# A change to a kernel

A Trainium2 kernel in Tile for eight cores. Each change is traced through the code before it is run; then its result is given, and at the end why.

## The reference

~~~python
import math
import jax, jax.numpy as jnp
from jax import lax
import numpy as np
D_MODEL = 1024
BATCH = 1
SEQ = 1024
DEPTH = 2
N_MIXERS = 2
N_META = 16
POOL_WINDOWS = (2, 4, 8, 16)
N_POOL_GROUPS = len(POOL_WINDOWS)
POOL_GC = D_MODEL // N_POOL_GROUPS
HEAD_DIM = 64
N_HEADS = D_MODEL // (2 * HEAD_DIM)
V_DIM = 2 * HEAD_DIM
Q_BLOCK = 128
N_BUCKETS = 32
MAX_DISTANCE = 128
D_FF = ((8 * D_MODEL + 3 * 256 - 1) // (3 * 256)) * 256
N_POOL_LAYERS = (DEPTH + 1) // 2
N_ATTN_LAYERS = DEPTH // 2
RMS_EPS = 1e-6
NEG_INF = -1e30
kernel_name = "hybrid_pool_diffattn_swiglu"
def rms_norm(x, g):
    xf = x.astype(jnp.float32)
    y = xf * lax.rsqrt(jnp.mean(xf * xf, axis=-1, keepdims=True) + RMS_EPS)
    return (y * g.astype(jnp.float32)).astype(x.dtype)
def pool_mixer(h, w_groups, scale):
    B, L, D = h.shape
    hf = h.astype(jnp.float32)
    c0 = jnp.concatenate([jnp.zeros((B, 1, D), jnp.float32), jnp.cumsum(hf, axis=1)], axis=1)
    t = jnp.arange(L)
    outs = []
    for g, w in enumerate(POOL_WINDOWS):
        sl = slice(g * POOL_GC, (g + 1) * POOL_GC)
        cg = c0[:, :, sl]
        lead = jnp.concatenate([jnp.zeros((B, w - 1, POOL_GC), jnp.float32), cg[:, : L + 1 - w]], axis=1)
        cnt = jnp.minimum(t + 1, w).astype(jnp.float32)[None, :, None]
        pooled = (cg[:, 1:] - lead) / cnt - hf[:, :, sl]
        outs.append(pooled.astype(h.dtype) @ w_groups[g])
    return jnp.concatenate(outs, axis=-1) * scale
def t5_causal_bucket(rel):
    n = jnp.maximum(rel, 0)
    max_exact = N_BUCKETS // 2
    nf = jnp.maximum(n, max_exact).astype(jnp.float32)
    large = max_exact + (jnp.log(nf / max_exact) / math.log(MAX_DISTANCE / max_exact)
                         * (N_BUCKETS - max_exact)).astype(jnp.int32)
    large = jnp.minimum(large, N_BUCKETS - 1)
    return jnp.where(n < max_exact, n, large)
def diff_attention(h, w_qkv, w_o, lq1, lk1, lq2, lk2, subln_g, rel_bias, lambda_init):
    B, L, D = h.shape
    Lp = ((L + Q_BLOCK - 1) // Q_BLOCK) * Q_BLOCK
    pad = ((0, 0), (0, Lp - L), (0, 0))
    qkv = h @ w_qkv
    q, k, v = jnp.split(qkv, 3, axis=-1)
    q = jnp.pad(q, pad).reshape(B, Lp, N_HEADS, 2, HEAD_DIM).transpose(0, 2, 3, 1, 4)
    k = jnp.pad(k, pad).reshape(B, Lp, N_HEADS, 2, HEAD_DIM).transpose(0, 2, 3, 1, 4)
    v = jnp.pad(v, pad).reshape(B, Lp, N_HEADS, V_DIM).transpose(0, 2, 1, 3).astype(jnp.float32)
    lam = (jnp.exp(jnp.sum(lq1.astype(jnp.float32) * lk1.astype(jnp.float32)))
           - jnp.exp(jnp.sum(lq2.astype(jnp.float32) * lk2.astype(jnp.float32))) + lambda_init)
    scale = 1.0 / math.sqrt(HEAD_DIM)
    kpos = jnp.arange(Lp)
    def block(i):
        q0 = i * Q_BLOCK
        qb = lax.dynamic_slice_in_dim(q, q0, Q_BLOCK, axis=3)
        rel = (q0 + jnp.arange(Q_BLOCK))[:, None] - kpos[None, :]
        bias = rel_bias[t5_causal_bucket(rel)].astype(jnp.float32).transpose(2, 0, 1)
        s = jnp.einsum('bhmqd,bhmkd->bhmqk', qb, k).astype(jnp.float32) * scale + bias[None, :, None]
        s = jnp.where(rel >= 0, s, NEG_INF)
        p = jax.nn.softmax(s, axis=-1)
        a = p[:, :, 0] - lam * p[:, :, 1]
        return jnp.einsum('bhqk,bhkv->bhqv', a, v)
    o = lax.map(block, jnp.arange(Lp // Q_BLOCK))
    o = o.transpose(1, 0, 3, 2, 4).reshape(B, Lp, N_HEADS, V_DIM)[:, :L]
    o = rms_norm(o, subln_g) * (1.0 - lambda_init)
    return o.reshape(B, L, D).astype(h.dtype) @ w_o
def swiglu(h, w_gate, w_up, w_down):
    return (jax.nn.silu(h @ w_gate) * (h @ w_up)) @ w_down
def setup_float32(seed: int = 0) -> dict:
    key = jax.random.key(0)
    ks = jax.random.split(key, 20)
    f32 = jnp.float32
    nrm = lambda k, s, sc: jax.random.normal(k, s, f32) * sc
    D, F = D_MODEL, D_FF
    return {
        "x": nrm(ks[0], (BATCH, SEQ, D), 1.0),
        "meta_tokens": nrm(ks[1], (N_META, D), 1.0),
        "rel_bias": nrm(ks[2], (N_BUCKETS, N_HEADS), 0.5),
        "mix_norm_g": 1.0 + nrm(ks[3], (DEPTH, D), 0.05),
        "ffn_norm_g": 1.0 + nrm(ks[4], (DEPTH, D), 0.05),
        "pool_w": nrm(ks[5], (N_POOL_LAYERS, N_POOL_GROUPS, POOL_GC, POOL_GC), POOL_GC ** -0.5),
        "pool_scale": 1.0 + nrm(ks[6], (N_POOL_LAYERS, D), 0.1),
        "attn_w_qkv": nrm(ks[7], (N_ATTN_LAYERS, D, 3 * D), D ** -0.5),
        "attn_w_o": nrm(ks[8], (N_ATTN_LAYERS, D, D), D ** -0.5),
        "lambda_q1": nrm(ks[9], (N_ATTN_LAYERS, HEAD_DIM), 0.1),
        "lambda_k1": nrm(ks[10], (N_ATTN_LAYERS, HEAD_DIM), 0.1),
        "lambda_q2": nrm(ks[11], (N_ATTN_LAYERS, HEAD_DIM), 0.1),
        "lambda_k2": nrm(ks[12], (N_ATTN_LAYERS, HEAD_DIM), 0.1),
        "subln_g": 1.0 + nrm(ks[13], (N_ATTN_LAYERS, V_DIM), 0.05),
        "ffn_w_gate": nrm(ks[14], (DEPTH, D, F), D ** -0.5),
        "ffn_w_up": nrm(ks[15], (DEPTH, D, F), D ** -0.5),
        "ffn_w_down": nrm(ks[16], (DEPTH, F, D), F ** -0.5),
        "final_norm_g": 1.0 + nrm(ks[17], (D,), 0.05),
    }
def reference_float32(x, meta_tokens, rel_bias, mix_norm_g, ffn_norm_g, pool_w, pool_scale,
              attn_w_qkv, attn_w_o, lambda_q1, lambda_k1, lambda_q2, lambda_k2, subln_g,
              ffn_w_gate, ffn_w_up, ffn_w_down, final_norm_g):
    B = x.shape[0]
    meta = jnp.broadcast_to(meta_tokens.astype(x.dtype)[None], (B, N_META, D_MODEL))
    h = jnp.concatenate([meta, x], axis=1)
    for i in range(DEPTH):
        hn = rms_norm(h, mix_norm_g[i])
        j = i // N_MIXERS
        if i % N_MIXERS == 0:
            h = h + pool_mixer(hn, pool_w[j], pool_scale[j])
        else:
            lambda_init = 0.8 - 0.6 * math.exp(-0.3 * i)
            h = h + diff_attention(hn, attn_w_qkv[j], attn_w_o[j], lambda_q1[j], lambda_k1[j],
                                   lambda_q2[j], lambda_k2[j], subln_g[j], rel_bias, lambda_init)
        h = h + swiglu(rms_norm(h, ffn_norm_g[i]), ffn_w_gate[i], ffn_w_up[i], ffn_w_down[i])
    h = rms_norm(h, final_norm_g)
    return h[:, N_META:]
_drawn_inputs = setup_float32
def setup_float32(seed=0):
    import zlib
    import numpy as np
    out = dict(_drawn_inputs(seed))
    spreads = {}
    factors = {}
    for name, (base, spread) in spreads.items():
        noise = np.random.default_rng([zlib.crc32(name.encode()), seed]).standard_normal(out[name].shape)
        drawn = base * np.exp(spread * noise) if base else spread * noise
        out[name] = __import__('jax').numpy.asarray(drawn.astype(out[name].dtype))
    for name, factor in factors.items():
        out[name] = (out[name] * factor).astype(out[name].dtype)
    return out
def setup_inputs():
    return {k: jnp.asarray(v).astype(jnp.bfloat16) for k, v in setup_float32(0).items()}
def reference(**inputs):
    out = reference_float32(**{k: v.astype(jnp.float32) for k, v in inputs.items()})
    return jax.tree.map(lambda v: v.astype(jnp.bfloat16), out)
~~~

## The kernel

This version passes the check below. Parts that the changes do not touch are left out, as marked.

~~~python
import math
from contextlib import ExitStack
import ml_dtypes
import numpy as np
import concourse.bass as bass
from concourse import mybir
from concourse.libnrt import ArmIdentity
from concourse.replica_groups import get_dma_mask_from_physical
BF = mybir.dt.bfloat16
F32 = mybir.dt.float32
A = mybir.AluOpType
AF = mybir.ActivationFunctionType
X = mybir.AxisListType.X
POOL = mybir.EngineType.Pool
GROUP = [list(range(8))]
WINDOWS = (2, 4, 8, 16)
D, FH, KT = 1024, 1408, 8
NF = FH // 128
EPS = 1e-6
LN_EXP = "natural_log_exp_and_others"
LAMBDA_INIT = 0.8 - 0.6 * math.exp(-0.3)
def input_shard_spec():
    return {}
def _bf(a):
    return np.ascontiguousarray(a).astype(ml_dtypes.bfloat16)
def _band_main():
    m = np.zeros((128, 5, 128), np.float32)
    k = np.arange(128)[:, None]
    n = np.arange(128)[None, :]
    for w, win in enumerate(WINDOWS):
        d = n - k
        m[:, w, :] = np.where((d >= 0) & (d < win), 1.0 / win, 0.0) - (d == 0)
    m[:, 4, :] = np.eye(128)
    return _bf(m.reshape(128, 640))
def _band_halo():
    out = np.zeros((8, 48, 5, 260), np.float32)
    for r in range(8):
        for half, owner in ((0, r), (1, r ^ 1)):
            base = half * 130
            halo = {}
            if owner == 0:
                for j in range(16):
                    halo[j - 16] = 32 + j
            else:
                for j in range(16):
                    halo[j - 16] = half * 16 + j
# ... lines 47 to 56 left out
            for c in range(2):
                out[r, 32 + 2 * owner + c, 4, base + 128 + c] = 1.0
    return _bf(out.reshape(8, 48, 1300))
def _bucket(rel):
    n = np.maximum(rel, 0)
    nf = np.maximum(n, 16).astype(np.float32)
    large = 16 + (np.log(nf / np.float32(16)) / np.float32(math.log(8.0)) * np.float32(16)).astype(np.int32)
    return np.where(n < 16, n, np.minimum(large, 31))
def _bias_onehot():
    m = np.zeros((33, 512), np.float32)
    for z in range(512):
        rel = 319 - z
        if rel < 0:
            m[32, z] = -1e30
        else:
            m[_bucket(np.array(rel)), z] += 1.0
            m[31, z] -= 1.0
    return _bf(m)
def _pieces(lo, hi):
    while lo < hi:
        e = min(hi, (lo // 512 + 1) * 512)
        yield lo, e
        lo = e
def kernel(tc, ins, outs):
# ... lines 81 to 85 left out
    class Ordered:
        def __init__(self, eng):
            self._eng = eng
        def __getattr__(self, name):
            fn = getattr(self._eng, name)
            def call(*a, **k):
                return tc.keep_in_program_order(fn(*a, **k))
            return call
    VE, AC, GP, SP = Ordered(nc.vector), Ordered(nc.scalar), Ordered(nc.gpsimd), Ordered(nc.sync)
    def mm(*a, **k):
        return tc.keep_in_program_order(nc.tensor.matmul(*a, **k))
    def act_set(name):
        tc.keep_in_program_order(nc.scalar.preload_act_table_set(name))
    def touch(dst, src):
        GP.tensor_copy(dst, src)
    nc.scalar.preload_act_table_set(LN_EXP)
    pid = nc.sync.partition_id()
    half = pid % 2
# ... lines 104 to 114 left out
    dram = es.enter_context(tc.tile_pool(name="dramp", bufs=1, space=bass.MemoryType.DRAM))
    hall = shared.tile([128, KT, 1040], BF, name="hall")
    recv = shared.tile([128, KT, 130], BF, name="recv")
    rall = shared.tile([128, 1040], F32, name="rall")
    oall = [shared.tile([128, 8, 64], BF, name=f"oall{h}") for h in range(2)]
    p0 = tc.sbuf_pool(name="p0", bufs=1)
    P0 = p0.__enter__()
    xo = P0.tile([128, D], BF, name="xo")
    xp = P0.tile([128, D], BF, name="xp")
    xh = P0.tile([128, D], BF, name="xh")
    wz = const.tile([128, 512], BF, name="wz")
    GP.memset(wz[:], 0.0)
    VE.memset(xh[:], 0.0)
    band = const.tile([128, 5, 128], BF, name="band")
    halo = P0.tile([128, 5, 260], BF, name="halo")
    VE.memset(halo[:], 0.0)
    gv = const.tile([41, 128], BF, name="gv")
    pw = P0.tile([128, 4, 2, 256], BF, name="pw")
# ... lines 133 to 146 left out
    def wtile(name, shape, tag):
        return wpool.tile(shape, BF, name=name, tag=tag)
    CH = ((0, 256), (256, 640), (640, 1024), (1024, 1408))
# ... lines 150 to 163 left out
    relb = const.tile([33, 1], BF, name="relb")
    VE.memset(relb[:], 1.0)
    SP.dma_start(out=relb[0:32, :], in_=ins["rel_bias"][:, bass.ds(pid, 1)])
    anti = const.tile([128, 128], BF, name="anti")
    SP.dma_start(out=anti[:], in_=anti_d[:, :])
    oh = const.tile([33, 512], BF, name="oh")
    SP.dma_start(out=oh[:], in_=oh_d[:, :])
    lam4 = const.tile([128, 4, 64], BF, name="lam4")
    for i, nme in enumerate(("lambda_q1", "lambda_k1", "lambda_q2", "lambda_k2")):
        SP.dma_start(out=lam4[:, i, :], in_=bass.AP(ins[nme], 0, [[0, 128], [1, 64]]))
    gfin = const.tile([128, 512], BF, name="gfin")
    SP.dma_start(out=wo, in_=ins["attn_w_o"][0].rearrange("(k p) f -> p k f", p=128))
    ones = const.tile([128, 128], BF, name="ones")
    VE.memset(ones[:], 1.0)
    ident2 = const.tile([128, 128], BF, name="ident2")
    epsc = const.tile([128, 1], F32, name="epsc")
    VE.memset(epsc[:], EPS)
    lnh = const.tile([128, 1], F32, name="lnh")
    VE.memset(lnh[:], math.log(0.5))
    gT = const.tile([128, 41], F32, name="gT")
    def fold(t):
        for w in (4, 2, 1):
            VE.tensor_tensor(t[:, 0:w, :], t[:, 0:w, :], t[:, w:2 * w, :], A.add)
    def rstd_of(out, ss, n, bias=0.0):
        AC.activation(out, ss, AF.Ln, scale=1.0 / n, bias=epsc[:])
        AC.activation(out, out, AF.Exp, scale=-0.5, bias=bias)
    h1 = const.tile([128, KT, 260], BF, name="h1")
    h2 = const.tile([128, KT, 130], BF, name="h2")
    rs3 = const.tile([128, 2, 64], F32, name="rs3")
    neglam = const.tile([128, 1], F32, name="neglam")
    tb = const.tile([128, 320], BF, name="tb")
    gsub = const.tile([128, 1], F32, name="gsub")
    ps0 = tc.psum_pool(name="ps0", bufs=8)
    PS = ps0.__enter__()
    def bank(name="bk"):
        return PS.tile([128, 512], F32, name=name, tag="bk")
    pwm = bank("pwm")
    for i in range(9):
        mm(pwm[:], wz[:, 0:128], wz[:], start=True, stop=True, skip_group_check=True)
    ss = P0.tile([128, 3], F32, name="ss")
    junk = P0.tile([128, D], BF, name="junk")
    sq = const.tile([128, KT, 260], BF, name="sq")
# ... lines 206 to 209 left out
    rs = P0.tile([128, 3], F32, name="rs")
    rstd_of(rs[:], ss[:], D)
    scaled = {}
    for j, (nm, np_, bw, width) in enumerate((("o", 128, band, 128), ("p", 128, band, 128), ("h", 128, halo, 260))):
        sb = P0.tile([np_, 4, width], BF, name="sb" + nm)
        VE.tensor_scalar(sb[:], bw[:, 0:4, :], rs[0:np_, j:j + 1], None, A.mult)
        scaled[nm] = sb
    xT = P0.tile([128, KT, 260], BF, name="xT")
    pl = P0.tile([128, KT, 260], BF, name="pl")
    def mix(m, w, dst):
        c = slice(128 * m, 128 * m + 128)
        p = bank()
        mm(p[:, 0:128], xo[:, c], scaled["o"][:, w, :], start=True, stop=False, skip_group_check=True)
        mm(p[:, 130:258], xp[:, c], scaled["p"][:, w, :], start=False, stop=False, skip_group_check=True)
        mm(p[:, 0:260], xh[:, c], scaled["h"][:, w, :], start=False, stop=True, skip_group_check=True)
        if m < 3:
            VE.tensor_scalar(dst[:, m, :], p[:, 0:260], gT[:, m:m + 1], None, A.mult)
        else:
            AC.activation(dst[:, m, :], p[:, 0:260], AF.Copy, scale=gT[:, m:m + 1])
    banks = [bank() for _ in range(KT)]
    for src, c0 in ((xo, 0), (xp, 130)):
        for m in range(KT):
# ... lines 232 to 235 left out
    pt = PS.tile([128, 1024], BF, name="ptb", tag="bk")
    tc.keep_in_program_order(nc.tensor.transpose(pt[:, 0:41], gv[:, :], ident[0:41, 0:41]))
    VE.tensor_copy(gT[:], pt[:, 0:41])
    VE.tensor_scalar(gsub[:], gT[:, 40:41], 1.0 - LAMBDA_INIT, None, A.mult)
    VE.tensor_scalar(ident2[:], ident, 2.0, None, A.mult)
    ssq = bank("ssq")
    P1p = None
    hg = const.tile([128, KT, 260], BF, name="hg")
    def poolw(m):
        g, mm_ = m // 2, m % 2
        p = bank()
        for k in range(2):
            mm(p[:, 0:260], pw[:, g, k, 128 * mm_:128 * mm_ + 128], pl[:, 2 * g + k, :], start=(k == 0), stop=(k == 1))
        VE.scalar_tensor_tensor(h1[:, m, :], p[:, 0:260], gT[:, 32 + m:33 + m], xT[:, m, :], A.mult, A.add)
        if m in (2, 5, 7):
            VE.tensor_scalar(hg[:, m, :], h1[:, m, :], gT[:, 16 + m:17 + m], None, A.mult)
        else:
            AC.activation(hg[:, m, :], h1[:, m, :], AF.Copy, scale=gT[:, 16 + m:17 + m])
        GP.tensor_tensor(sq[:, m, :], h1[:, m, :], h1[:, m, :], A.mult)
    for step in ("m0", "m1", "m2", "m3", "m4", "m5", "w0", "w1", "m6", "m7", "w2", "w3", "w4", "w5", "w6", "w7"):
        m = int(step[1])
        if step[0] == "m":
            mix(m, m // 2, pl)
        else:
            poolw(m)
    p0.__exit__(None, None, None)
    P1p = tc.sbuf_pool(name="p1", bufs=1, reuse_waits="tile")
    P1 = P1p.__enter__()
    rst = P1.tile([128, 260], F32, name="rst")
    act = P1.tile([128, NF, 260], BF, name="act")
    def gated(f, pg, pu):
        gs = P1.tile([128, 260], F32, name="gs", bufs=2)
        us = P1.tile([128, 260], F32, name="us", bufs=2)
        VE.tensor_tensor(gs[:], pg[:, 0:260], rst[:], A.mult)
        VE.tensor_tensor(us[:], pu[:, 0:260], rst[:], A.mult)
        th = P1.tile([128, 260], F32, name="th", bufs=2)
        AC.activation(th[:], gs[:], AF.Tanh, scale=0.5)
        a1 = P1.tile([128, 260], F32, name="a1", bufs=2)
        VE.scalar_tensor_tensor(a1[:], th[:], 1.0, gs[:], A.add, A.mult)
        VE.tensor_tensor(act[:, f, :], a1[:], us[:], A.mult)
    prev = None
    for f in range(NF):
        pg, pu = bank("pg"), bank("pu")
        for t, p in ((g0, pg), (u0, pu)):
            for k in range(KT):
                mm(p[:, 0:260], t[:, k, 128 * f:128 * f + 128], hg[:, k, :], start=(k == 0), stop=(k == KT - 1))
            if f == 1 and t is g0:
                fold(sq)
                mm(ssq[:, 0:260], ones[:], sq[:, 0, :], start=True, stop=True)
                rstd_of(rst[:], ssq[:, 0:260], D)
                act_set("exp_and_others")
        if f:
            gated(f - 1, *prev)
        prev = (pg, pu)
    gated(NF - 1, *prev)
    bl = bank("bl")
    mm(bl[0:1, :], relb[:], oh[:], start=True, stop=True)
    brow = const.tile([1, 512], BF, name="brow")
    VE.tensor_copy(brow[:], bl[0:1, :])
    bdr = dram.tile([1, 512], BF, name="bdr")
# ... lines 296 to 299 left out
    lp = const.tile([128, 2, 64], F32, name="lp")
    VE.tensor_tensor(lp[:, 0, :], lam4[:, 0, :], lam4[:, 1, :], A.mult)
    VE.tensor_tensor(lp[:, 1, :], lam4[:, 2, :], lam4[:, 3, :], A.mult)
    ls = const.tile([128, 2], F32, name="ls")
# ... lines 304 to 306 left out
    VE.tensor_scalar(neglam[:], neglam[:], -LAMBDA_INIT, None, A.add)
    act_set(LN_EXP)
    part = P1.tile([128, KT, 130], BF, name="part")
    own = P1.tile([128, KT, 130], F32, name="own")
    sq2 = sq[:, :, 0:130]
    h2g = P1.tile([128, KT, 130], BF, name="h2g")
    rst2 = const.tile([128, 130], F32, name="rst2")
    PIECES = ((0, 2), (2, 4), (4, 6), (6, 7), (7, 8))
    NP = len(PIECES)
    with tc.collective(replica_groups=GROUP, shared_outs=[hall[:], recv[:], rall[:], oall[0][:], oall[1][:]], sems=2 * NP + 7) as cc:
        def down(m):
            p = bank()
            for f in range(NF):
                mm(p[:, 0:260], d0[:, f, 128 * m:128 * m + 128], act[:, f, :], start=(f == 0), stop=(f == NF - 1))
            AC.activation(part[:, m, :], p[:, 130:260], AF.Copy, scale=0.5)
            VE.scalar_tensor_tensor(own[:, m, :], p[:, 0:130], 0.5, h1[:, m, 0:130], A.mult, A.add)
        def pair_send(js):
            for arm in tc.SwitchCoreId([POOL], n=128):
                pa = pa_of[arm.logical ^ 1]
                for j in js:
                    a, b = PIECES[j]
                    cc.remote_dma(recv[:, a:b, :], part[:, a:b, :], remote_sem=cc.sems[j], pid=pa.pnc, routing_id=pa.rid, dma_engine_mask=0xFFFF)
            for j in js:
                a, b = PIECES[j]
                cc.wait_inc(cc.sems[j], 16, acquire=[recv[:, a:b, :]])
        def residual(j):
            a, b = PIECES[j]
            VE.tensor_tensor(h2[:, a:b, :], own[:, a:b, :], recv[:, a:b, :], A.add)
            AC.activation(sq2[:, a:b, :], h2[:, a:b, :], AF.Square)
            for m in range(a, b):
                VE.tensor_scalar(h2g[:, m, :], h2[:, m, :], gT[:, 8 + m:9 + m], None, A.mult)
        def gather(j):
            a, b = PIECES[j]
            inc = cc.remote_dma_broadcast_einops(hall[:, a:b, :].rearrange("p k (r f) -> p k r f", r=8), h2g[:, a:b, :], remote_sem=cc.sems[NP + j], repeat="R p k f -> S p k R f")
            cc.wait_inc(cc.sems[NP + j], inc, acquire=[hall[:, a:b, :]])
# ... lines 342 to 355 left out
        for j in (2, 3, 4):
            gather(j)
        P1p.__exit__(None, None, None)
        ps0.__exit__(None, None, None)
        P2p = tc.sbuf_pool(name="p2", bufs=1, reuse_waits="tile")
        P2 = P2p.__enter__()
        qT = P2.tile([128, 1024], BF, name="qT")
        kT = P2.tile([128, 1040], BF, name="kT")
        v = P2.tile([128, 8, 128], BF, name="v")
        hm = P2.tile([128, KT, 16], BF, name="hm")
        vE = P2.tile([128, 4, 128], BF, name="vE")
        vL = P2.tile([128, 128], BF, name="vL")
        rcol = P2.tile([128, 9], F32, name="rcol")
        prs = wtile("prs", [128, 6, 1152], "wC")
        for i in range(6):
            GP.memset(prs[:, i, :], 0.0)
        psa = tc.psum_pool(name="psa", bufs=1, reuse_waits="tile")
        PA = psa.__enter__()
        pkt = PA.tile([128, 1024], F32, name="s", bufs=2)
        pqt = PA.tile([128, 1024], F32, name="s", bufs=2)
        pk = [pqt[:, 0:512], pkt[:, 0:512]]
        pq = [pqt[:, 512:1024], pkt[:, 512:1024]]
        pv = [PA.tile([128, 4, 128], F32, name="pt", bufs=2) for i in range(2)]
        pm = PA.tile([128, 4, 128], F32, name="po", bufs=2)[:].rearrange("p a b -> p (a b)")
        px = PA.tile([128, 4, 128], F32, name="po", bufs=2)[:].rearrange("p a b -> p (a b)")
        ra = rall[:].rearrange("p (r f) -> p r f", r=8)
        def qk(k, i, t, c):
            ha = hall[:, k, :].rearrange("p (r f) -> p r f", r=8)
            mm(t[i], wqkv[:, k, c:c + 128], ha[:, 4 * i:4 * i + 4, 0:128], start=(k == 0), stop=(k == KT - 1))
        def vv(k):
            ha = hall[:, k, :].rearrange("p (r f) -> p r f", r=8)
            for r in range(8):
                mm(pv[r // 4][:, r % 4, :], ha[:, r, 0:128], wqkv[:, k, 256:384], start=(k == 0 and r % 4 == 0), stop=(k == KT - 1), skip_group_check=True)
        def qkv(k):
            for t, c in ((pk, 128), (pq, 0)):
                for i in (1, 0):
                    qk(k, i, t, c)
            vv(k)
# ... lines 394 to 401 left out
        rj = P2.tile([128, 128], F32, name="rj")
# ... lines 403 to 405 left out
        def pad_q(a, b):
            for mp in range(2):
                VE.tensor_copy(qz[64 * mp:64 * mp + 64, mp, a:b], qT[64 * mp:64 * mp + 64, a:b])
# ... lines 409 to 422 left out
        def scaled_evac(src, dst, i, sc):
            VE.scalar_tensor_tensor(dst[:, 512 * i:512 * i + 512].rearrange("p (r f) -> p r f", r=4), src[i].rearrange("p (r f) -> p r f", r=4), sc, ra[:, 4 * i:4 * i + 4, 0:128], A.mult, A.mult)
# ... lines 425 to 433 left out
        def v_evac(*rs):
            for r in rs:
                AC.activation(v[:, r, :], pv[r // 4][:, r % 4, :], AF.Copy, scale=rcol[:, r:r + 1])
        v_evac(0, 1, 2, 3, 4)
        def wload(name, src, cols, tag, trig, t=None, lo=0, hi=FH):
            t = wtile(name, [128, KT, FH], tag) if t is None else t
            vw = src[1].rearrange("(k p) f -> p k f", p=128)
            touch(t[0:1, 0, lo:lo + 1], trig)
            for a in range(lo, hi, 352):
                SP.dma_start(out=t[:, :, a:a + 352], in_=vw[:, :, cols + a:cols + a + 352])
            return t
        def wloadd(name, r0, tag, trig):
            t = wtile(name, [128, NF, D], tag)
            vw = wd[1].rearrange("(k p) f -> p k f", p=128)
            touch(t[0:1, 0, 0:1], trig)
            for a, b in ((0, 3), (3, 6), (6, 9), (9, 11)):
                SP.dma_start(out=t[:, a:b, :], in_=vw[:, r0 + a:r0 + b, :])
            return t
        trig = rall[0:1, 0:1]
        g1 = [wload("g1a", wg, 0, "wD", trig), None]
        u1 = [wload("u1a", wu, 0, "wE", trig), None]
        g1[1] = wload("g1b", wg, FH, "wA", trig, hi=704)
        osend = [P2.tile([128, 8, 64], BF, name=f"osend{h}") for h in range(2)]
        seq = ((0, 2), (0, 3), (0, 1), (0, 0), (1, 3), (1, 2), (1, 1), (1, 0))
        sc, Pd, ats, pos = {}, {}, {}, {}
        def keys(i):
            return 256 * i[1] + 192 + 64 * i[0]
        def blocks(i):
            n = keys(i)
            return [128 * b for b in range(2 * i[1] + 2)] + ([n - 64] if i[0] else [])
        def score(i, mp):
            n = keys(i)
            t = 512 * i[0] + 128 * i[1]
            rows = slice(0, 128)
            q = qz[:, mp, t:t + 128]
            if i == seq[0]:
                rows = slice(64 * mp, 64 * mp + 64)
                q = qT[rows, t:t + 128]
            s = PA.tile([128, 1024], F32, name="s", bufs=2)
            split = n == 1024
            if split:
                if mp == 0:
                    pos["x"] = PA.tile([128, 4, 128], F32, name="pt", bufs=2)
                sm = pos["x"][:, mp, 0:16]
            else:
                sm = s[:, n:n + 16]
            for a, b in _pieces(0, n if split else n + 16):
                e = min(b, n)
                if a < e:
                    mm(s[:, a:e], q, kT[rows, a:e], start=True, stop=False, skip_group_check=True)
                if b > n:
                    mm(sm, q, kT[rows, 1024:1040], start=(a == n), stop=False, skip_group_check=True)
            if split:
                mm(sm, q, kT[rows, 1024:1040], start=(mp == 0), stop=False, skip_group_check=True)
            o = 320 - n
            for a, b in _pieces(max(0, n - 304), n):
                mm(s[:, a:b], anti[:], tb[:, o + a:o + b], start=False, stop=True, skip_group_check=True)
            if i[1] == 0:
                o = 112 - 64 * i[0]
                mm(sm, anti[:], tb[:, o:o + 16], start=False, stop=True, skip_group_check=True)
            nm = P2.tile([128, 1], F32, name="nm", bufs=4)
            if split:
                nm2 = P2.tile([128, 1], F32, name="nm2", bufs=2)
                VE.tensor_reduce(nm2[:], sm, X, A.max, negate=True)
                VE.tensor_reduce(nm[:], s[:, 0:n], X, A.max, negate=True)
                VE.tensor_tensor(nm[:], nm[:], nm2[:], A.min)
            else:
                VE.tensor_reduce(nm[:], s[:, 0:n + 16], X, A.max, negate=True)
            sc[i, mp] = (s, sm, nm, split)
        def probs(i, mp):
            n = keys(i)
            s, sm, nm, split = sc.pop((i, mp))
            pr = prs[:, (2 * seq.index(i) + mp) % 6, :]
            l = P2.tile([128, 1], F32, name="l", bufs=6)
            if split:
                l2 = P2.tile([128, 1], F32, name="l2", bufs=2)
                AC.activation(pr[:, n:n + 16], sm, AF.Exp, bias=nm[:], accum_out=l2[:])
                AC.activation(pr[:, 0:n], s[:, 0:n], AF.Exp, bias=nm[:], accum_out=l[:])
                GP.tensor_tensor(l[:], l[:], l2[:], A.add)
            else:
                AC.activation(pr[:, 0:n + 16], s[:, 0:n + 16], AF.Exp, bias=nm[:], accum_out=l[:])
            Pd[i, mp] = (pr, l)
        def norm(i, mp):
            pr, l = Pd[i, mp]
            r = P2.tile([128, 1], F32, name="r", bufs=4)
            VE.reciprocal(r[:], l[:])
            d = P2.tile([128, 128], BF, name="d", bufs=6)
            eng = VE if i == seq[-1] else GP
            if mp == 0:
                eng.tensor_scalar(d[:], ident, r[:], None, A.mult)
            else:
                eng.tensor_scalar(d[:], ident, r[:], neglam[:], A.mult, A.mult)
            Pd[i, mp] = (pr, d)
        def transpose(i, g):
            cols = blocks(i)[4 * g:4 * g + 4]
            w = len(cols)
            if not w:
                return
            if g == 0:
                ats[i] = P2.tile([128, 9, 128], BF, name="at", bufs=3)
            at = ats[i]
            pt = PA.tile([128, 4, 128], F32, name="pt", bufs=2)
            for n, c in enumerate(cols):
                for mp in range(2):
                    pr, d = Pd[i, mp]
                    mm(pt[:, n, :], pr[:, c:c + 128], d[:], start=(mp == 0), stop=(mp == 1), skip_group_check=True)
            if g or i == seq[-1]:
                VE.tensor_copy(at[:, 4 * g:4 * g + w, :], pt[:, 0:w, :])
            else:
                AC.activation(at[:, 0:w, :], pt[:, 0:w, :], AF.Copy)
        def values(i):
            at = ats.pop(i)
            h, j = i
            po = pos[h][:, j, :]
            nb = len(blocks(i))
            for b in range(nb):
                lhs = v[:, b, :] if b < nb - 1 else (vL[:] if h else vE[:, j, :])
                mm(po, lhs, at[:, b, :], start=(b == 0), stop=(b == nb - 1), skip_group_check=True)
        def new_po(h):
            pos[h] = PA.tile([128, 4, 128], F32, name="po", bufs=2)
        osqs = {}
        def square(h):
            osqs[h] = osq = P2.tile([128, 4, 128], BF, name="osq")
            AC.activation(osq[:], pos[h][:], AF.Square)
        def rms(h):
            pss = PA.tile([128, 4, 128], F32, name="pt", bufs=2)
            mm(pss[:], ones[:], osqs[h][:], start=True, stop=True, skip_group_check=True)
            ors = P2.tile([128, 4, 128], F32, name="ors")
            return (lambda: AC.activation(ors[:], pss[:], AF.Ln, scale=1.0 / 128, bias=epsc[:]),
                    lambda: AC.activation(ors[:], ors[:], AF.Exp, scale=-0.5),
                    lambda: VE.scalar_tensor_tensor(osend[h][:].rearrange("p r f -> p (r f)"), pos[h][:].rearrange("p a b -> p (a b)"), gsub[:], ors[:].rearrange("p a b -> p (a b)"), A.mult, A.mult))
        def exchange(h):
            sem = cc.sems[2 * NP + 1 + h]
            inc = cc.remote_dma_broadcast_einops(oall[h][:], osend[h][:], remote_sem=sem, rearrange="R p S f -> S p R f")
            cc.wait_inc(sem, inc, acquire=[oall[h][:]])
        def warm(n, tag="pt"):
            t = PA.tile([128, 4, 128], F32, name=tag, bufs=2)[:].rearrange("p a b -> p (a b)")
            for _ in range(n):
                mm(t, wz[:, 0:128], wz[:], start=True, stop=True, skip_group_check=True)
        h1f = h1[:].rearrange("p a b -> p (a b)")
        h3 = h1f[:, 0:1024].rearrange("p (h k t) -> p h k t", h=2, k=KT)
        h3g = h1f[:, 1024:2048].rearrange("p (h k t) -> p h k t", h=2, k=KT)
        sq3 = sq[:].rearrange("p a b -> p (a b)")[:, 0:1024].rearrange("p (h k t) -> p h k t", h=2, k=KT)
        def project(h, p, m0, m1):
            for m in range(m0, m1):
                for a in range(8):
                    mm(p[:, m - m0, :], wo[:, a, 128 * m:128 * m + 128], oall[h][:, a, :], start=(a == 0 and m == m0), stop=(a == 7), skip_group_check=True)
            w = m1 - m0
            VE.tensor_tensor(h3[:, h, m0:m1, :], p, h2[:, m0:m1, 64 * h:64 * h + 64], A.add)
            VE.tensor_tensor(h3g[:, h, m0:m1, :], h3[:, h, m0:m1, :], gT[:, 24 + m0:24 + m1].rearrange("p (m o) -> p m o", o=1).to_broadcast([128, w, 64]), A.mult)
            AC.activation(sq3[:, h, m0:m1, :], h3[:, h, m0:m1, :], AF.Square)
        def fold3(h):
            t = sq3[:, h]
            for w in (4, 2, 1):
                VE.tensor_tensor(t[:, 0:w, :], t[:, 0:w, :], t[:, w:2 * w, :], A.add)
        def rstd3(h, p, folded=False):
            if not folded:
                fold3(h)
            mm(p, ones[:], sq3[:, h, 0, :], start=True, stop=True, skip_group_check=True)
            rstd_of(rs3[:, h, :], p, D)
        def gate_up(h, pg, pu, f0, fs, which="gu"):
            for c, ws, p in (("g", g1, pg), ("u", u1, pu)):
                if c not in which:
                    continue
                for f in fs:
                    t, ff = ws[f // NF], f % NF
                    for k in range(KT):
                        rhs = h3g[:, :, k, :] if h is None else h3g[:, h, k, :]
                        out = p[:, f - f0, :]
                        if h is None:
                            out = out.rearrange("p (h t) -> p h t", h=2)
                        mm(out, t[:, k, 128 * ff:128 * ff + 128], rhs, start=(f == f0 and k == 0), stop=(k == KT - 1), skip_group_check=True)
        E2, E3, E1, E0, L3, L2, L1, L0 = seq
        for j, i in enumerate(seq[:4]):
            score(i, 0)
            if j >= 1:
                norm(seq[j - 1], 1)
            if j >= 2:
                transpose(seq[j - 2], 0)
            probs(i, 0)
            if j == 0:
                pad_q(384, 512)
            score(i, 1)
            norm(i, 0)
            if j < 2:
                warm((3, 6)[j], "po" if j == 0 else "pt")
            probs(i, 1)
            if j == 0:
                v_evac(5, 6, 7)
            if j == 1:
                pad_q(0, 256)
                pad_q(512, 1024)
                GP.tensor_copy(vE[0:64, :, :], v[0:64, :, :].rearrange("p (j o) f -> p j o f", o=2)[:, :, 1, :])
            if j >= 2:
                transpose(seq[j - 2], 1)
            if j == 3:
                new_po(0)
                values(E2)
        score(L3, 0)
        norm(E0, 1)
        transpose(E1, 0)
        values(E3)
        probs(L3, 0)
        score(L3, 1)
        norm(L3, 0)
        transpose(E0, 0)
        values(E1)
        probs(L3, 1)
        score(L2, 0)
        norm(L3, 1)
        values(E0)
        square(0)
        probs(L2, 0)
        score(L2, 1)
        norm(L2, 0)
        lnE, expE, outE = rms(0)
        lnE()
        expE()
        outE()
        exchange(0)
        transpose(L3, 0)
        probs(L2, 1)
        transpose(L3, 1)
        transpose(L3, 2)
        score(L1, 0)
        norm(L2, 1)
        wload("g1b", wg, FH, "wA", osend[0][0:1, 0, 0:1], t=g1[1], lo=704)
        new_po(1)
        probs(L1, 0)
        values(L3)
        score(L1, 1)
        norm(L1, 0)
        transpose(L2, 0)
        probs(L1, 1)
        transpose(L2, 1)
        score(L0, 0)
        norm(L1, 1)
        probs(L0, 0)
        values(L2)
        po3 = PA.tile([128, 4, 128], F32, name="po", bufs=2)[:].rearrange("p a b -> p (a b)")
        halves = [po3[:, c:c + 256].rearrange("p (m t) -> p m t", m=4) for c in (0, 256)]
        project(0, halves[0], 0, 4)
        score(L0, 1)
        norm(L0, 0)
        transpose(L1, 0)
        probs(L0, 1)
        transpose(L1, 1)
        norm(L0, 1)
        project(0, halves[1], 4, 8)
        transpose(L0, 0)
        values(L1)
        def banks64():
            t = PA.tile([128, 1024], F32, name="s", bufs=2)
            return [t[:, c:c + 512].rearrange("p (f t) -> p f t", t=64) for c in (0, 512)]
        c1 = banks64()
        gate_up(0, c1[0], c1[1], 0, range(2), "g")
        values(L0)
        square(1)
        gate_up(0, c1[0], c1[1], 0, range(2, 4), "g")
        lnL, expL, outL = rms(1)
        lnL()
        expL()
        outL()
        rstd3(0, po3[:, 0:64])
        exchange(1)
        trig = osend[1][0:1, 0, 0:1]
        u1[1] = wload("u1b", wu, FH, "wB", trig)
        d1 = [wloadd("d1a", 0, "wC", trig), None]
        gate_up(0, c1[0], c1[1], 0, range(4, 8), "g")
        gate_up(0, c1[0], c1[1], 0, range(8), "u")
        act_set("exp_and_others")
        P2p.__exit__(None, None, None)
        trig = oall[1][0:1, 0, 0:1]
        P3p = tc.sbuf_pool(name="p3", bufs=1, reuse_waits="tile")
        P3 = P3p.__enter__()
        touch(gfin[0:1, 0:1], trig)
        for ct in range(2):
            SP.dma_start(out=gfin[64 * ct:64 * ct + 64, :], in_=bass.AP(ins["final_norm_g"], 512 * ct, [[0, 64], [1, 512]]))
        pair = P3.tile([128, 128], F32, name="pair")
        act1 = P3.tile([128, 2, 2 * NF, 64], BF, name="act1")
        def gated(pg, pu, h, f0, nf):
            w = 128 if h is None else 64
            r = rs3[:].rearrange("p h t -> p (h t)") if h is None else rs3[:, h, :]
            rb = r.rearrange("p (o f) -> p o f", o=1).to_broadcast([128, nf, w])
            gs, us, th = [P3.tile([128, 512], F32, name=n, bufs=2)[:, 0:nf * w].rearrange("p (f t) -> p f t", f=nf) for n in ("gs3", "us3", "th3")]
            VE.tensor_tensor(gs, pg[:, 0:nf, :], rb, A.mult)
            VE.tensor_tensor(us, pu[:, 0:nf, :], rb, A.mult)
            AC.activation(th, gs, AF.Tanh, scale=0.5)
            VE.scalar_tensor_tensor(th, th, 1.0, gs, A.add, A.mult)
            if h is None:
                VE.tensor_tensor(act1[:, :, f0:f0 + nf, :].rearrange("p h f t -> p f h t"), th.rearrange("p f (h t) -> p f h t", h=2), us.rearrange("p f (h t) -> p f h t", h=2), A.mult)
            else:
                VE.tensor_tensor(act1[:, h, f0:f0 + nf, :], th, us, A.mult)
        for m0 in (0, 4):
            project(1, PA.tile([128, 4, 128], F32, name="pt", bufs=2)[:].rearrange("p a b -> p (a b)")[:, 0:256].rearrange("p (m t) -> p m t", m=4), m0, m0 + 4)
        d1[1] = wloadd("d1b", NF, "wF", trig)
        c2 = banks64()
        gate_up(0, c2[0], c2[1], 8, range(8, 11))
        fold3(1)
        gated(c1[0], c1[1], 0, 0, 8)
        gated(c2[0], c2[1], 0, 8, 3)
        act_set(LN_EXP)
        rstd3(1, PA.tile([128, 4, 128], F32, name="po", bufs=2)[:, 0, 0:64], folded=True)
        act_set("exp_and_others")
        psa.__exit__(None, None, None)
        ps3 = tc.psum_pool(name="ps3", bufs=1, reuse_waits="tile")
        PB = ps3.__enter__()
        py0 = PB.tile([128, 512], F32, name="py", bufs=2)
        ss3 = PB.tile([128, 512], F32, name="ss3")
        PB.tile([128, 512], F32, name="spare")
        def pair_of(w):
            return [PB.tile([128, 512], F32, name="pb", bufs=4)[:].rearrange("p (f t) -> p f t", t=w) for _ in range(2)]
        for ct in range(2):
            VE.tensor_tensor(pair[:, 64 * ct:64 * ct + 64], ident[:, 0:64], ident[:, 64:128], A.add)
        for h, f0, nf in ((1, 0, 8), (1, 8, 3), (None, 11, 4), (None, 15, 4), (None, 19, 3)):
            pg, pu = pair_of(64 if h else 128)
            gate_up(h, pg, pu, f0, range(f0, f0 + nf))
            gated(pg, pu, h, f0, nf)
        act_set(LN_EXP)
        fs = P3.tile([128, 3], F32, name="fs")
        ft = P3.tile([128, 2], F32, name="ft")
        jk = P3.tile([128, 512], BF, name="jk")
        yr = P3.tile([128, 2, 512], BF, name="yr")
        ys = P3.tile([128, 2, 512], BF, name="ys")
        def finish(hf, cols):
            for n, c in enumerate(cols):
                mm(ss3[:, 256 + hf:257 + hf], pair[:], fs[:, c:c + 1], start=(n == 0), stop=(n == len(cols) - 1), skip_group_check=True)
            AC.activation(ft[:, hf:hf + 1], ss3[:, 256 + hf:257 + hf], AF.Ln, scale=1.0 / (4 * D), bias=epsc[:])
            AC.activation(ft[:, hf:hf + 1], ft[:, hf:hf + 1], AF.Exp, scale=-0.5, bias=lnh[:])
            VE.tensor_scalar(ys[:, hf, :], yr[:, hf, :], ft[:, hf:hf + 1], None, A.mult)
        for n, (hf, c0, w) in enumerate(((0, 0, 512), (1, 0, 256), (1, 256, 256))):
            py = py0 if n == 0 else PB.tile([128, 512], F32, name="py", bufs=2)
            for m in range(w // 128):
                for ct in range(2):
                    mm(py[64 * ct:64 * ct + 64, 128 * m:128 * m + 128], h3[:, hf, 4 * ct + c0 // 128 + m, :], ident2[:], start=(m == 0), stop=False, skip_group_check=True)
            for f in range(2 * NF):
                for ct in range(2):
                    c = 512 * ct + c0
                    mm(py[64 * ct:64 * ct + 64, 0:w], act1[:, hf, f, :], d1[f // NF][:, f % NF, c:c + w], start=False, stop=(f == 2 * NF - 1), skip_group_check=True)
                if n == 1 and f == 10:
                    finish(0, (0,))
            AC.activation(jk[:, 0:w], py[:, 0:w], AF.Square, accum_out=fs[:, n:n + 1])
            VE.tensor_tensor(yr[:, hf, c0:c0 + w], py[:, 0:w], gfin[:, c0:c0 + w], A.mult)
        finish(1, (1, 2))
        fin = cc.sems[2 * NP + 3:2 * NP + 7]
        for arm in tc.SwitchCoreId([POOL], n=128):
            r = arm.logical % 8
            pa = pa_of[arm.logical - r]
            sends = ((hall[:, r, 0:512], ys[:, 0, :]), (hall[:, r, 512:768], yr[:, 1, 0:256]), (hall[:, r, 768:1024], yr[:, 1, 256:512]), (rall[:, r:r + 1], ft[:, 1:2]))
            for n, (dst, src) in enumerate(sends):
                if r:
                    cc.remote_dma(dst, src, remote_sem=fin[n], pid=pa.pnc, routing_id=pa.rid, dma_engine_mask=get_dma_mask_from_physical(arm.pa.phys, pa.phys))
                else:
                    arrivals = sum(get_dma_mask_from_physical(pa_of[arm.logical + q].phys, pa.phys).bit_count() for q in range(1, 8))
                    acq = (hall[:, 1:8, 0:512], hall[:, 1:8, 512:768], hall[:, 1:8, 768:1024], rall[:, 1:8])[n]
                    cc.wait_inc(fin[n], arrivals, acquire=[acq])
        ov = outs[0][0].rearrange("(r h p) (c f) -> h c p r f", h=2, p=64, c=2)
        def store(hf, lo, hi, src):
            for ct in range(2):
                SP.dma_start(out=ov[hf, ct, :, lo:hi, :], in_=src[64 * ct:64 * ct + 64])
        with tc.If(pid == 0):
            store(0, 0, 1, ys[:, 0:1, :])
            store(0, 1, 8, hall[:, 1:8, 0:512])
        for r in range(1, 8):
            row = hall[:, r, 512:1024]
            if r in (4, 7):
                AC.activation(row, row, AF.Copy, scale=rall[:, r:r + 1])
            else:
                VE.tensor_scalar(row, row, rall[:, r:r + 1], None, A.mult)
        with tc.If(pid == 0):
            store(1, 0, 1, ys[:, 1:2, :])
            store(1, 1, 3, hall[:, 1:3, 512:1024])
            store(1, 3, 8, hall[:, 3:8, 512:1024])
    ps3.__exit__(None, None, None)
    P3p.__exit__(None, None, None)
    es.close()
~~~

## The check

Each version is built for the chip and then run in the instruction-level simulator with its race detector on. The run must end, and the outputs must be finite and agree with the reference within bounds. A version can fail by a data race, a semaphore race, a deadlock, NaN or inf, wrong values, a read of memory that it has not written, or a refusal by the build. The simulator fills memory that was never written with NaN and refuses most reads of bytes that still belong to an earlier tile. Tile gives a tile its slot at its first write; tiles of one tag take their slots in the order in which the code first writes them, while other ready work may be reordered; a deadlock over slots is found when the kernel is built.

## Change 1, to the kernel above

~~~diff
--- before.py
+++ after.py
@@ -556,7 +556,7 @@
             osqs[h] = osq = P2.tile([128, 4, 128], BF, name="osq")
             AC.activation(osq[:], pos[h][:], AF.Square)
         def rms(h):
-            pss = PA.tile([128, 4, 128], F32, name="pt", bufs=2)
+            pss = PA.tile([128, 4, 128], F32, name="pt" if h else "po", bufs=2)
             mm(pss[:], ones[:], osqs[h][:], start=True, stop=True, skip_group_check=True)
             ors = P2.tile([128, 4, 128], F32, name="ors")
             return (lambda: AC.activation(ors[:], pss[:], AF.Ln, scale=1.0 / 128, bias=epsc[:]),
@@ -578,6 +578,7 @@
             for m in range(m0, m1):
                 for a in range(8):
                     mm(p[:, m - m0, :], wo[:, a, 128 * m:128 * m + 128], oall[h][:, a, :], start=(a == 0 and m == m0), stop=(a == 7), skip_group_check=True)
+        def residual3(h, p, m0, m1):
             w = m1 - m0
             VE.tensor_tensor(h3[:, h, m0:m1, :], p, h2[:, m0:m1, 64 * h:64 * h + 64], A.add)
             VE.tensor_tensor(h3g[:, h, m0:m1, :], h3[:, h, m0:m1, :], gT[:, 24 + m0:24 + m1].rearrange("p (m o) -> p m o", o=1).to_broadcast([128, w, 64]), A.mult)
@@ -666,40 +667,48 @@
         transpose(L2, 0)
         probs(L1, 1)
         transpose(L2, 1)
+        def bank(tag):
+            return PA.tile([128, 4, 128], F32, name=tag, bufs=2)[:].rearrange("p a b -> p (a b)")
+        def half_bank(tag):
+            return bank(tag)[:, 0:256].rearrange("p (m t) -> p m t", m=4)
+        def pair_of(w):
+            t = PA.tile([128, 1024], F32, name="s", bufs=2)
+            return [t[:, c:c + 512].rearrange("p (f t) -> p f t", t=w) for c in (0, 512)]
         score(L0, 0)
         norm(L1, 1)
         probs(L0, 0)
         values(L2)
-        po3 = PA.tile([128, 4, 128], F32, name="po", bufs=2)[:].rearrange("p a b -> p (a b)")
-        halves = [po3[:, c:c + 256].rearrange("p (m t) -> p m t", m=4) for c in (0, 256)]
-        project(0, halves[0], 0, 4)
         score(L0, 1)
         norm(L0, 0)
+        w0 = half_bank("po")
+        project(0, w0, 0, 4)
         transpose(L1, 0)
         probs(L0, 1)
         transpose(L1, 1)
         norm(L0, 1)
-        project(0, halves[1], 4, 8)
+        residual3(0, w0, 0, 4)
+        w1 = half_bank("pt")
+        project(0, w1, 4, 8)
         transpose(L0, 0)
+        residual3(0, w1, 4, 8)
+        fold3(0)
         values(L1)
-        def banks64():
-            t = PA.tile([128, 1024], F32, name="s", bufs=2)
-            return [t[:, c:c + 512].rearrange("p (f t) -> p f t", t=64) for c in (0, 512)]
-        c1 = banks64()
-        gate_up(0, c1[0], c1[1], 0, range(2), "g")
+        c1 = pair_of(64)
+        gate_up(0, c1[0], c1[1], 0, range(1), "g")
         values(L0)
         square(1)
-        gate_up(0, c1[0], c1[1], 0, range(2, 4), "g")
+        gate_up(0, c1[0], c1[1], 0, range(1, 3), "g")
         lnL, expL, outL = rms(1)
         lnL()
         expL()
         outL()
-        rstd3(0, po3[:, 0:64])
         exchange(1)
+        ss3 = PA.tile([128, 4, 128], F32, name="po", bufs=2)[:].rearrange("p a b -> p (a b)")
+        rstd3(0, ss3[:, 0:64])
         trig = osend[1][0:1, 0, 0:1]
         u1[1] = wload("u1b", wu, FH, "wB", trig)
         d1 = [wloadd("d1a", 0, "wC", trig), None]
-        gate_up(0, c1[0], c1[1], 0, range(4, 8), "g")
+        gate_up(0, c1[0], c1[1], 0, range(3, 8), "g")
         gate_up(0, c1[0], c1[1], 0, range(8), "u")
         act_set("exp_and_others")
         P2p.__exit__(None, None, None)
@@ -711,7 +720,7 @@
             SP.dma_start(out=gfin[64 * ct:64 * ct + 64, :], in_=bass.AP(ins["final_norm_g"], 512 * ct, [[0, 64], [1, 512]]))
         pair = P3.tile([128, 128], F32, name="pair")
         act1 = P3.tile([128, 2, 2 * NF, 64], BF, name="act1")
-        def gated(pg, pu, h, f0, nf):
+        def gate(pg, pu, h, nf):
             w = 128 if h is None else 64
             r = rs3[:].rearrange("p h t -> p (h t)") if h is None else rs3[:, h, :]
             rb = r.rearrange("p (o f) -> p o f", o=1).to_broadcast([128, nf, w])
@@ -719,36 +728,35 @@
             VE.tensor_tensor(gs, pg[:, 0:nf, :], rb, A.mult)
             VE.tensor_tensor(us, pu[:, 0:nf, :], rb, A.mult)
             AC.activation(th, gs, AF.Tanh, scale=0.5)
+            return gs, us, th
+        def gate_out(gs, us, th, h, f0, nf):
             VE.scalar_tensor_tensor(th, th, 1.0, gs, A.add, A.mult)
             if h is None:
                 VE.tensor_tensor(act1[:, :, f0:f0 + nf, :].rearrange("p h f t -> p f h t"), th.rearrange("p f (h t) -> p f h t", h=2), us.rearrange("p f (h t) -> p f h t", h=2), A.mult)
             else:
                 VE.tensor_tensor(act1[:, h, f0:f0 + nf, :], th, us, A.mult)
-        for m0 in (0, 4):
-            project(1, PA.tile([128, 4, 128], F32, name="pt", bufs=2)[:].rearrange("p a b -> p (a b)")[:, 0:256].rearrange("p (m t) -> p m t", m=4), m0, m0 + 4)
+        w2, w3 = half_bank("pt"), half_bank("pt")
+        project(1, w2, 0, 4)
+        project(1, w3, 4, 8)
         d1[1] = wloadd("d1b", NF, "wF", trig)
-        c2 = banks64()
+        e1 = gate(c1[0], c1[1], 0, 8)
+        residual3(1, w2, 0, 4)
+        residual3(1, w3, 4, 8)
+        fold3(1)
+        act_set(LN_EXP)
+        c2 = pair_of(64)
         gate_up(0, c2[0], c2[1], 8, range(8, 11))
-        fold3(1)
-        gated(c1[0], c1[1], 0, 0, 8)
-        gated(c2[0], c2[1], 0, 8, 3)
-        act_set(LN_EXP)
-        rstd3(1, PA.tile([128, 4, 128], F32, name="po", bufs=2)[:, 0, 0:64], folded=True)
+        rstd3(1, ss3[:, 64:128])
         act_set("exp_and_others")
-        psa.__exit__(None, None, None)
-        ps3 = tc.psum_pool(name="ps3", bufs=1, reuse_waits="tile")
-        PB = ps3.__enter__()
-        py0 = PB.tile([128, 512], F32, name="py", bufs=2)
-        ss3 = PB.tile([128, 512], F32, name="ss3")
-        PB.tile([128, 512], F32, name="spare")
-        def pair_of(w):
-            return [PB.tile([128, 512], F32, name="pb", bufs=4)[:].rearrange("p (f t) -> p f t", t=w) for _ in range(2)]
+        gate_out(*e1, 0, 0, 8)
+        e2 = gate(c2[0], c2[1], 0, 3)
+        gate_out(*e2, 0, 8, 3)
         for ct in range(2):
             VE.tensor_tensor(pair[:, 64 * ct:64 * ct + 64], ident[:, 0:64], ident[:, 64:128], A.add)
         for h, f0, nf in ((1, 0, 8), (1, 8, 3), (None, 11, 4), (None, 15, 4), (None, 19, 3)):
             pg, pu = pair_of(64 if h else 128)
             gate_up(h, pg, pu, f0, range(f0, f0 + nf))
-            gated(pg, pu, h, f0, nf)
+            gate_out(*gate(pg, pu, h, nf), h, f0, nf)
         act_set(LN_EXP)
         fs = P3.tile([128, 3], F32, name="fs")
         ft = P3.tile([128, 2], F32, name="ft")
@@ -762,7 +770,7 @@
             AC.activation(ft[:, hf:hf + 1], ft[:, hf:hf + 1], AF.Exp, scale=-0.5, bias=lnh[:])
             VE.tensor_scalar(ys[:, hf, :], yr[:, hf, :], ft[:, hf:hf + 1], None, A.mult)
         for n, (hf, c0, w) in enumerate(((0, 0, 512), (1, 0, 256), (1, 256, 256))):
-            py = py0 if n == 0 else PB.tile([128, 512], F32, name="py", bufs=2)
+            py = bank("pt")
             for m in range(w // 128):
                 for ct in range(2):
                     mm(py[64 * ct:64 * ct + 64, 128 * m:128 * m + 128], h3[:, hf, 4 * ct + c0 // 128 + m, :], ident2[:], start=(m == 0), stop=False, skip_group_check=True)
@@ -804,6 +812,6 @@
             store(1, 0, 1, ys[:, 1:2, :])
             store(1, 1, 3, hall[:, 1:3, 512:1024])
             store(1, 3, 8, hall[:, 3:8, 512:1024])
-    ps3.__exit__(None, None, None)
+    psa.__exit__(None, None, None)
     P3p.__exit__(None, None, None)
     es.close()
~~~

### Trace

1. The diff, in order.
 - `rms`: `pss` for `h == 0` moves from tag "pt" to "po"; `h == 1` stays on "pt".
 - `project` keeps only its matmuls. A new `residual3` takes the add into `h3`, the product into `h3g` and the Square into `sq3`.
 - `bank`, `half_bank` and `pair_of` are defined on `PA` (tags "po"/"pt" one bank, "s" two banks).
 - `po3` and `halves` become `w0` ("po") and `w1` ("pt"). `fold3(0)` is added after the second `residual3(0, ...)`.
 - The `c1` gate matmuls are split 1, 2, 5. `ss3` becomes a "po" tile, used by `rstd3(0, ss3[:, 0:64])` and `rstd3(1, ss3[:, 64:128])`.
 - `gated` splits into `gate` and `gate_out`. `w2` and `w3` are "pt" tiles. `c2` comes later. `folded=True` is dropped.
 - `ps3` goes; the late pairs use "s", `py` uses "pt", and `psa` exits at the end.

2. Tag "po": can its two slots deadlock? First writes run `px`, `pm`, the `warm` tile of `j == 0`, `pos[0]`, `pss` of `rms(0)`, `pos[1]`, `w0`, `ss3`. `pss` follows `pos[0]` and takes the other slot, whose warm tile has no reader. `pos[1]` needs `square(0)`, `outE` or `lnE` finished; all are traced before `values(L3)`. `w0` takes the remaining slot. `ss3` needs `outL()` for `pos[1]` or `residual3(0, w0, 0, 4)` for `w0`, both earlier than `rstd3(0, ...)`, and neither needs a later matmul. No cycle.

3. Tag "pt" late on: transpose(L1,0), transpose(L1,1), `w1`, transpose(L0,0), `pss` of `rms(1)`, `w2`, `w3`, three `py`. `w1` waits for the Scalar copy of L1's first group. transpose(L0,0) waits for the Vector copy of L1's second group, which precedes `norm(L0, 1)`. `pss` waits for the Vector copy of L0 or for `residual3(0, w1, 4, 8)`, which needs only the `w1` matmuls. `w2` and `w3` wait for the other of these two and for `lnL`. The first two `py` tiles wait for `residual3(1, ...)`. The third waits for the readers `jk` and `yr` of the first. Each release is upstream of the claim, so the order is sound.

4. Tag "s": score(L0,0), score(L0,1), `c1`, `c2`, five pairs. `c1` follows `probs(L0, 0)`. `c2` takes the slot freed by `probs(L0, 1)`. The first loop pair needs `c1`, read by `gate(c1[0], c1[1], 0, 8)` earlier; the second needs `c2`, read by `gate(c2[0], ...)` earlier. Widths: 8 × 64 = 512 columns, 4 × 128 = 512, one bank each. PSUM stays at 4 + 2 + 2 = 8 banks. That holds.

5. Do the shared columns of `ss3` break an accumulation? `rstd3(0)` writes 0:64, `rstd3(1)` writes 64:128, `finish` writes 256 and 257, each with its own start. A start matmul clears the bank's has_written bits, not its data, by the Trainium skill's PSUM page. None of these groups is open when the next begins: the two matmuls of `finish(1, (1, 2))` are adjacent. The data in 256 is read by Ln under tile dependencies. No damage.

6. Names: `bank` is rebound inside `kernel`, and the older closures `mix`, `poolw`, `down` look it up when called; the printed calls of `mix` and `poolw` come earlier. The calls of `down` are not printed (left-out lines); they need `part` and `act` of `P1`, whose pool exits before `PA` is entered. `pair` and `pair_of` are distinct. `w0` to `w3` and `e1`, `e2` are assigned before use.

7. Does every `h3g` read have its writer? `gate_up(0, c1...)` loops `k` over 0 to 7, reading `h3g[:, 0, k, :]`. `residual3(0, w0, 0, 4)` fills 0 to 3 and `residual3(0, w1, 4, 8)` fills 4 to 7, both traced earlier. For half 1, both `residual3(1, ...)` calls come before the loop with `h == 1`. Written.

8. Activation sets: Tanh in `gate(c1...)` follows `act_set("exp_and_others")`. Then `act_set(LN_EXP)` precedes Ln in `rstd3(1, ...)`, and `exp_and_others` is reloaded before the Tanh of `c2`. `rstd3(0, ...)` runs before the first switch. The sets match.

9. How often is `sq3` folded? The unchanged code is `def rstd3(h, p, folded=False):` with `if not folded: fold3(h)`. No hunk touches it: the hunk at 578 adds one line, and the next maps 666 to 667, which leaves nothing in between. For half 0 the new text calls `fold3(0)` after `residual3(0, w1, 4, 8)`, then `rstd3(0, ss3[:, 0:64])` with `folded` at its default. For half 1 it calls `fold3(1)`, then `rstd3(1, ss3[:, 64:128])`, whose former `folded=True` is gone. So both halves fold twice.

10. Is a second fold harmless? `fold3` runs `t[:, 0:w, :] += t[:, w:2 * w, :]` for w = 4, 2, 1, in place, without clearing the upper parts. With slices s0 to s7, after the first pass: t0 = S (the whole sum), t1 = s1+s5+s3+s7, t2 = s2+s6, t3 = s3+s7, and t4 to t7 unchanged. Second pass, w = 4: t0 = S+s4, t1 = s1+2s5+s3+s7, t2 = s2+2s6, t3 = s3+2s7. Then w = 2: t0 = S+s4+s2+2s6, t1 = s1+2s5+2s3+3s7. Then w = 1: t0 = s0+2s1+2s2+3s3+2s4+3s5+3s6+4s7. The weights add to 20 where 8 are right.

11. Size of the effect: `rstd_of(rs3[:, h, :], p, D)` divides by D and takes the power -0.5. With slices of similar size the mean square is about 2.5 times too large, so `rs3` is about 0.63 of its value. `gate` multiplies both `gs` and `us` by it, so the gated product falls to roughly 0.4 or less. Does anything downstream cancel it? The final norm scales h3 plus FFN together; `h3` enters `py` through `ident2` unscaled by `rs3`, so the mixture of residual and FFN changes for every token. The result is finite, since the sum stays positive.

12. Does the double fold also race? All folds sit on the Vector engine under tile dependencies, and the ones matmul reads `sq3[:, h, 0, :]` afterwards. Ordered, therefore only the value is wrong.

13. Weighing: slots, banks, names and table sets close. The double fold is certain on every schedule, touches all tokens of the last FFN, and raises nothing before the comparison. The forecast is a run that ends with finite output differing from the reference well beyond rounding.

Verdict before the run: it gives wrong values (chance of passing: 3 in 100).

### Result

The version gave wrong values.

~~~text
AssertionError: relative error 2.241094e-01 > 2e-2
assert 0.22410941406142892 < 0.02
~~~

## Trying a fix

Step 9 finds the fault. The relative error 2.241094e-01 against the bound 2e-2 is the wrong sum of step 10 reaching `rs3` in both halves. The repair keeps the new early `fold3` calls and takes the fold out of `rstd3`, so each half folds once.

~~~diff
--- before.py
+++ after.py
@@ -588,7 +588,5 @@
             for w in (4, 2, 1):
                 VE.tensor_tensor(t[:, 0:w, :], t[:, 0:w, :], t[:, w:2 * w, :], A.add)
-        def rstd3(h, p, folded=False):
-            if not folded:
-                fold3(h)
+        def rstd3(h, p):
             mm(p, ones[:], sq3[:, h, 0, :], start=True, stop=True, skip_group_check=True)
             rstd_of(rs3[:, h, :], p, D)
~~~

Both callers of `rstd3` pass two arguments and follow an explicit `fold3` of their half, which follows both `residual3` calls of that half. The ones matmul then reads the plain sum of eight slices. No tile, slot, bank or semaphore is added, and six Vector adds disappear. The first run ended without a race or deadlock report, so the remaining risk is a smaller numeric fault hidden under the large one, which the printed code does not show. Chance of passing: 95 in 100.

The patched version passed the check.

The run confirms that one fold per half brings the values within the bound, and that nothing else in change 1 fails this check; the patched version was not run on a chip. The patch cures the fault and gives up no overlap and no part of the change, only the `folded` option, which no printed caller still uses. The six Vector adds it counts are two calls of `fold3` with three each. No other printed place needs mending.

## Why change 1 failed

The rule comes from the code: `fold3` works in place and may run only once on each half of `sq3`, because slices 1 to 3 keep partial sums and slices 4 to 7 their own squares. The passing kernel kept to it in two ways, inside `rstd3` for half 0 and by `fold3(1)` with `folded=True` for half 1. Change 1 lost both. A chip executes the same additions, so it would be wrong too (not run).

The trace in hindsight. The forecast was right, and by the real cause. Steps 9 and 10 decided it; the weights, their total of 20 and the factors 2.5 and 0.63 recount, the factors for slices of similar size. Two side remarks are false, and neither decides the verdict. Step 11 says that the gated product falls to roughly 0.4 or less; that holds only where the gate input is not negative. The product is silu of the gate times up, and for a negative gate the sigmoid factor grows when its input shrinks, so the ratio lies above 0.4. Step 3 says that `residual3(0, w1, 4, 8)` needs only the `w1` matmuls; `VE` keeps program order, so it also stands behind the Vector copy in `transpose(L0, 0)`, which is upstream of `pss` as well. Step 6 rested partly on left-out lines: the calls of `down` are not printed. The patched version differs only in the head of `rstd3` and passed, so the tag order, the shared columns of `ss3`, the rebinding of `bank` and the table sets closed in steps 2 to 8 were sound under this check. The trace named no second fault.

To carry over. When a change hoists a call such as `fold3` out of a helper that runs it by default, read the helper's flag at every call site and count how often an in-place reduction runs on each buffer.
